# A change to a kernel

A Trainium2 kernel in Tile. Each change is traced through the code before it is run; then its result is given, and at the end why.

## The inputs

From the reference program:

~~~python
D_MODEL = 1024
BATCH = 1
SEQ = 256
DEPTH = 2
NORM_EPS = 1e-6
N_MOD = 6
Q_BLOCK = 128
NEG_INF = -1e30
SSD_HEADS = 16
SSD_HEAD_DIM = 64
SSD_INNER = SSD_HEADS * SSD_HEAD_DIM
SSD_STATE = 128
SSD_GROUPS = 2
SSD_CONV = 4
SSD_CONV_CH = SSD_INNER + 2 * SSD_GROUPS * SSD_STATE
SSD_CHUNK = 128
MLA_HEADS = 8
MLA_Q_RANK = 384
MLA_KV_RANK = 256
MLA_NOPE = 64
MLA_ROPE = 32
MLA_V = 64
ROPE_THETA = 10000.0
GLA_HEADS = 4
GLA_DK = 128
GLA_DV = 256
GLA_GATE_RANK = 16
GLA_GATE_NORM = 16.0
GLA_CHUNK = 64
NSA_HEADS = 8
NSA_GROUPS = 2
NSA_HEAD_DIM = 64
NSA_CMP_BLOCK = 32
NSA_CMP_STRIDE = 16
NSA_CMP_HIDDEN = 256
NSA_SEL_BLOCK = 64
NSA_N_SEL = 16
NSA_WINDOW = 512
NSA_FORCE = 1e4
FFN_HIDDEN = -(-8 * D_MODEL // (3 * 256)) * 256
L0_SIZES = (SSD_INNER, SSD_CONV_CH, SSD_HEADS, MLA_Q_RANK, MLA_KV_RANK, MLA_ROPE)
L0_IN = sum(L0_SIZES)
L0_CAT = SSD_INNER + MLA_HEADS * MLA_V
L1_IN = sum(L1_SIZES)
L1_CAT = GLA_HEADS * GLA_DV + NSA_HEADS * NSA_HEAD_DIM
DEPTH_2 = 1
def setup_inputs(seed=0):
    out = dict(first_inputs(seed))
    for name, value in second_inputs(seed + 1).items():
        if name != "x":
            out[name + "_2"] = value
    return out
def setup_inputs(seed=0):
    import zlib
    import numpy as np
    out = dict(_drawn_inputs(seed))
    spreads = {}
    factors = {'l0_conv_b': 5.803,
     'l0_d_skip': 2.888,
     'l0_q_a_norm_g': 8.0,
     'l0_kv_a_norm_g': 3.098,
     'l1_ada_b': 2.788,
     'l1_b_gk': 8.0,
     'l1_cmp_pos': 3.804,
     'norm_mix_g_2': 8.0,
     'gmlp_norm_g_2': 8.0,
     'norm_xa_g_2': 8.0,
     'norm_mem_g_2': 8.0,
     'norm_ffn_g_2': 47.104,
     'final_g_2': 32.277}
    for name, (base, spread) in spreads.items():
        noise = np.random.default_rng([zlib.crc32(name.encode()), seed]).standard_normal(out[name].shape)
        drawn = base * np.exp(spread * noise) if base else spread * noise
        out[name] = jnp.asarray(drawn.astype(out[name].dtype))
    for name, factor in factors.items():
        out[name] = (out[name] * factor).astype(out[name].dtype)
    return out
~~~

## The kernel

This version passes the check below. Parts that the changes do not touch are left out, as marked.

~~~python
import contextlib
import math
import numpy as np
import concourse.bass as bass
import concourse.tile as tile
from concourse import mybir
F32 = mybir.dt.float32
F32R = mybir.dt.float32r
B06 = mybir.dt.bfloat16
F16 = mybir.dt.float16
I32 = mybir.dt.int32
U32 = mybir.dt.uint32
# ... lines 13 to 16 left out
T = 256
NEG = -1e30
# ... lines 19 to 157 left out
def tile_kernel(tc, A, out, tap=None, stop=None):
    nc = tc.nc
    V, S, G, PE = nc.vector, nc.scalar, nc.gpsimd, nc.tensor
# ... lines 161 to 163 left out
    with contextlib.ExitStack() as ctx:
# ... lines 165 to 168 left out
        def ps_at(shape, dt=F32, name="at"):
            return pp.tile(shape, dt, name=name, tag="at", bufs=4)
        def ps_lo(shape, dt=F32, name="lo"):
            return pp.tile(shape, dt, name=name, tag="lo", bufs=2)
        def accs():
            return [[f([128, 512], name="acc") for _ in range(2)] for f in (ps_lo, ps_at)]
# ... lines 175 to 183 left out
        def load(src):
# ... lines 185 to 190 left out
            with pinned():
                S.activation(wh[:, :n], w[:, :n], AF.Copy)
# ... lines 193 to 202 left out
        def mm3(ps, lh, rh, start, stop):
            PE.matmul(ps, lh[0], rh[0], start=start, stop=False, skip_group_check=True)
            PE.matmul(ps, lh[0], rh[1], start=False, stop=False, skip_group_check=True)
            PE.matmul(ps, lh[1], rh[0], start=False, stop=stop, skip_group_check=True)
        def mm3s(ps, pairs, start, stop):
            for i, (lh, rh) in enumerate(pairs):
                PE.matmul(ps, lh[0], rh[0], start=start and i == 0, stop=False, skip_group_check=True)
                PE.matmul(ps, lh[1], rh[0], start=False, stop=False, skip_group_check=True)
            for i, (lh, rh) in enumerate(pairs):
                PE.matmul(ps, lh[0], rh[1], start=False, stop=stop and i == len(pairs) - 1, skip_group_check=True)
        def sl(p, *i):
            return (p[0][(slice(None),) + i], p[1][(slice(None),) + i])
        def lin_b(src, u0, n, h, nk, kper, cper, evac, bank=None):
# ... lines 216 to 234 left out
        def lin_a(src, u0, h, nk, kper, N, evac, between=None):
# ... lines 236 to 247 left out
        def split(dst, src, i=None):
            S.activation(dst[0], src, AF.Copy)
            return V.tensor_tensor(dst[1], src, dst[0], op=ALU.subtract).ins
# ... lines 251 to 255 left out
        def pair(pool, shape, name, bufs=None):
            return (pool.tile(shape, F32R, name=name + "h", tag=name + "h", bufs=bufs),
                    pool.tile(shape, F32R, name=name + "l", tag=name + "l", bufs=bufs))
# ... lines 259 to 264 left out
        def tail(acc, parts, post, between=None):
            turns = []
            for tb in range(2):
                for half in range(2):
                    for i, (a, w) in enumerate(parts):
                        mm_t(acc, a, w, tb, half, False, i == len(parts) - 1)
                turns.append(post(acc[tb], tb))
            for tb, f in enumerate(turns):
# ... lines 273 to 276 left out
        def lin_k(src, pool, chunks, post, turn, pre, keep=3, begun=None):
# ... lines 278 to 280 left out
            for k, get in enumerate(chunks):
                if k < len(begun):
                    a, w = begun[k]
                    split([t[:, 128:] for t in a], get()[:, 128:])
# ... lines 285 to 287 left out
                a = pair(pool, [128, T], "a", bufs=keep)
                split(a, get())
# ... lines 290 to 304 left out
        it = cst.tile([128, 128], I32, name="it")
        G.iota(it, pattern=[[1, 128]], base=0, channel_multiplier=-1)
        ident = cst.tile([128, 128], F32, name="ident")
        V.tensor_scalar(ident, it, 0.0, None, op0=ALU.is_equal)
        identb = cst.tile([128, 128], B06, name="identb")
        V.tensor_copy(identb, ident)
# ... lines 311 to 313 left out
        cb = cst.tile([128, 256], B06, name="cb")
        V.memset(cb[:, :128], 0.0)
        V.tensor_scalar(cb[:, 128:], it, 0.0, NEG, op0=ALU.is_gt, op1=ALU.mult)
        def rms_steps(groups, n, out, eng=None, apart=False):
            ng = len(groups)
            first, sums = True, []
            for g, parts in enumerate(groups):
                sum_ = None
                for i, a in enumerate(parts):
# ... lines 323 to 334 left out
            ps = ps_at([128, 2, ng], name="ss")
            for g, sum_ in enumerate(sums):
                for tb in range(2):
                    PE.matmul(ps[:, tb, g:g + 1], sum_[:, tb * 128:tb * 128 + 128], ones[:, :1],
                              start=first, stop=True, skip_group_check=True)
# ... lines 340 to 344 left out
            for g in range(ng):
                o = ps_at([128, T], name="rstd")
# ... lines 347 to 351 left out
        def rsqrt(r, ss, scale):
            v, y, a = r[:, 0], r[:, 1], r[:, 2]
            V.tensor_scalar(v, ss, scale, EPS, op0=ALU.mult, op1=ALU.add)
# ... lines 355 to 360 left out
        def transpose(ps, src, ident_=None):
            n = src.shape[0]
            PE.transpose(ps, src, ident[:n, :n])
        def norm(src, out, n=1024, pin=False, between=None, eng=None):
            m = len(src)
            t = pools.hp.tile([128, 8], F32, name="nw", tag="nw", bufs=6)
            for i, a in enumerate(src):
# ... lines 368 to 391 left out
        def rows(cols):
            gr = early.tile([128, 2, 512], F32, name="gr", tag="gr", bufs=1)
            for half in range(2):
                p = ps_at([128, 4, 128], name="gr")
# ... lines 396 to 399 left out
                S.activation(gr[:, half], p.rearrange("p a b -> p (a b)"), AF.Copy)
            return gr
        def postnorm(y, gr, tb, n, t):
# ... lines 403 to 405 left out
            def scale(half):
                if half == 0:
                    V.tensor_tensor(t[:, half], y[half], gr[:, half], op=ALU.mult)
            norm(y, r, pin=True, between=scale)
            if tb in (1,):
# ... lines 411 to 414 left out
                def late():
                    for half, xh in enumerate(halves(x, tb)):
                        V.scalar_tensor_tensor(xh, t[:, half], r, xh, op0=ALU.mult, op1=ALU.add)
                return lambda: (n.turn(tb, halves(x, tb), (t, d)), late())
            for half, xh in enumerate(halves(x, tb)):
# ... lines 420 to 424 left out
        class raw:
            def __init__(self, hpool, gain, shift=None, ps=None):
                self.W = T + 2 if shift is not None else T
                self.gain, self.ps = gain, ps or (lambda tb: (ps_at, ps_lo)[tb])
                self.h = [t[:, :, :self.W] for t in pair(hpool, [128, 8, T + 2], "h", bufs=1)]
                self.r = hpool.tile([128, T], F32, name="hr", tag="hr", bufs=1)
                self.tok = hpool.tile([128, 2], F32, name="ht", tag="ht", bufs=1)
                if shift is not None:
                    split((self.h[0][:, :, T:], self.h[1][:, :, T:]), shift[:, :, None].to_broadcast([128, 8, 2]))
            def turn(self, tb, src=None, more=None):
# ... lines 435 to 437 left out
                for half, p in enumerate(ps):
                    for e in range(4):
                        cols = slice(e * 128, e * 128 + 128)
                        if more:
                            PE.matmul(p[:, e], src[half][:, cols], ident, start=e == 0, stop=False,
                                      skip_group_check=True)
                        else:
                            transpose(p[:, e], src[half][:, cols])
                for half, p in enumerate(ps):
                    for e in range(4):
                        if more:
                            PE.matmul(p[:, e], more[0][:, half, e * 128:e * 128 + 128], more[1], start=False,
                                      stop=e == 3, skip_group_check=True)
                for half, p in enumerate(ps):
                    for c in range(4 * half, 4 * half + 4):
                        S.activation(self.h[0][:, c, s], p[:, c % 4], AF.Copy, scale=self.gain[:, c:c + 1])
# ... lines 454 to 463 left out
            def spread(self):
                o = ps_at([128, T], name="rstd")
# ... lines 466 to 469 left out
                S.activation(self.r, o, AF.Copy)
            def fin(self, pool, dst, ps, func=AF.Identity, scale=1.0):
# ... lines 472 to 474 left out
                V.tensor_scalar(b, ps[:, T:T + 1], scale, None, op0=ALU.mult)
                P = slice(0, dst.shape[0])
                S.activation(dst, t[P], func, bias=b[P], scale=scale)
# ... lines 478 to 509 left out
        def side_by_side(held, mats, wait=False):
# ... lines 511 to 513 left out
            for i, m in enumerate(mats):
# ... lines 515 to 518 left out
        def attend(ap, heads, full=False, first=True, last=True, gate=None, held=None, wait=False):
            w, m = 512 if full else 384, len(heads)
            rng = [(0, 256), (256, 512)] if full else [(0, 128), (128, 384)]
            def front():
                ss = [ps_at([128, w], name="sc") for _ in heads]
                nm = ap.tile([128, 4, m], F32, name="nm", tag="nm", bufs=4)
                for qb, (a, e) in enumerate(rng):
                    for s, (q, k, _, _, bias) in zip(ss, heads):
                        PE.matmul(s[:, a:e], q[:, qb * 128:qb * 128 + 128], k if full or qb else k[:, :128],
                                  start=qb == 0, stop=full, skip_group_check=True)
                if not full:
                    for s, (_, _, _, _, bias) in zip(ss, heads):
                        PE.matmul(s[:, 0:128], identb, bias[:, 128:256], start=False, stop=True, skip_group_check=True)
                        PE.matmul(s[:, 128:384], identb, bias, start=False, stop=True, skip_group_check=True)
                Ps = [ap.tile([128, w], F32, name="P", tag="P", bufs=3) for _ in heads]
                for i, s in enumerate(ss):
                    for qb, (a, e) in enumerate(rng):
                        V.tensor_reduce(nm[:, qb, i:i + 1], s[:, a:e], AX.X, ALU.max, negate=True)
                for i, s in enumerate(ss):
                    for qb, (a, e) in enumerate(rng):
                        S.activation(Ps[i][:, a:e], s[:, a:e], AF.Exp, bias=nm[:, qb, i:i + 1],
# ... lines 540 to 543 left out
                for i, P in enumerate(Ps):
                    for qb, (a, e) in enumerate(rng):
                        V.tensor_scalar(P[:, a:e], P[:, a:e], nm[:, qb, i:i + 1], None, op0=ALU.mult)
                return Ps
            def back(Ps):
                mats = []
                for P, (_, _, v, o, _) in zip(Ps, heads):
                    pt = ps_at([128, w], name="pt")
# ... lines 552 to 555 left out
                    S.activation(PT, pt, AF.Copy)
                    def one(v=v, o=o, PT=PT):
                        PE.matmul(o(), v[0], PT[:, 0:256], start=first, stop=False, skip_group_check=True)
                    def two(v=v, o=o, PT=PT):
                        t, a, e = (o(), 256, 512) if full else (o()[:, 128:256], 256, 384)
                        PE.matmul(t, v[1], PT[:, a:e], start=False, stop=last, skip_group_check=True)
                    mats.append([one, two])
                h = held if held is not None else []
                for i, mm in enumerate(mats):
# ... lines 565 to 579 left out
        def layer0():
            with contextlib.ExitStack() as ctx0:
                h = [t[:, :, :T] for t in pair(early, [128, 8, T + 2], "h", bufs=1)]
# ... lines 583 to 589 left out
                for half in range(2):
                    p = ps_at([128, 512], name="pc")
# ... lines 592 to 595 left out
                def tokens(tb):
                    nc.sync.dma_start(x[:, tb], A["x"][:, tb])
                    norm(halves(x, tb), r0[:, tb:tb + 1])
                    for half in range(2):
                        S.activation(halves(xr, tb)[half], halves(x, tb)[half], AF.Copy, scale=r0[:, tb:tb + 1])
                        p = ps_at([128, 4, 128], name="xt")
                        for e in range(4):
                            transpose(p[:, e], halves(xr, tb)[half][:, e * 128:e * 128 + 128])
                        S.activation(xn[:, 4 * half:4 * half + 4, tb * 128:tb * 128 + 128], p, AF.Copy)
                row = [ps_lo([1, 512], name="row") for _ in range(2)]
                def shift(k):
# ... lines 607 to 611 left out
                    if k == 7:
                        p = ps_at([128, 8], name="prow")
                        for half in range(2):
                            S.activation(crow[:, 512 * half:512 * half + 512], row[half], AF.Copy)
                        for k in range(8):
                            PE.matmul(p[:, k:k + 1], crow[:, 128 * k:128 * k + 128], ones[:1, :1],
                                      start=k == 0, stop=k == 7, skip_group_check=True)
                        V.tensor_tensor(mod[0][:, 0:8], p, vec("ada_b0", 0, 8), op=ALU.add)
                def scale(k):
# ... lines 621 to 626 left out
                for i, f in enumerate("PDPDPDPDPDPDPDPD"):
# ... lines 628 to 634 left out
                    else:
                        scale(id_)
                        id_ += 1
                ahead(A["w0"][4])
                for k in range(8):
                    b = mod[0][:, k:k + 1]
                    S.activation(xn[:, k], xn[:, k], AF.Copy, scale=der[0][:, k:k + 1])
                    S.activation(h[0][:, k], xn[:, k], AF.Identity, bias=b)
                    V.scalar_tensor_tensor(h[1][:, k], xn[:, k], b, h[0][:, k], op0=ALU.add, op1=ALU.subtract)
                st.close()
                P0 = ctx0.enter_context(tpool(name="l0", bufs=1))
                Q = opened("l0q", side="right")
                Q0 = Q.pool
                xbc = P0.tile([128, 12, T], F32, name="xbc")
                misc = P0.tile([128, T], F32, name="misc")
                qa = Q0.tile([128, 3, T], F32, name="qa")
                kva = Q0.tile([128, 2, T], F32, name="kva")
                zs = P0.tile([128, 8, T], F32, name="zs")
                om = P0.tile([128, 4, T], F32, name="om")
                lo, hi = slice(64, 96), slice(96, 128)
                def conv(c, ps):
                    rw = Q0.tile([128, T + 3], F32, name="rw", tag="rw", bufs=2)
                    V.memset(rw[:, 0:3], 0.0)
                    S.activation(rw[:, 3:], ps, AF.Copy)
                    t = Q0.tile([128, T], F32, name="ct", tag="ct", bufs=2)
                    S.activation(t, ps, AF.Identity, scale=vec("conv_w", 4 * c + 3), bias=vec("conv_b", c))
                    for j in range(3):
                        V.scalar_tensor_tensor(t, rw[:, j:j + T], vec("conv_w", 4 * c + j), t,
                                               op0=ALU.mult, op1=ALU.add)
                    S.activation(xbc[:, c], t, AF.Silu)
                todo = [(0, (2 + i // 8,), (i % 8,)) for i in range(24)]
                def fill(n, pool, bufs=2):
                    for _ in range(n):
                        if todo:
                            ada(*todo.pop(0), pool, bufs)
                lin_b(A["w0"], 4, 1, h, 8, 8, 1, lambda c, ps: S.activation(misc, ps, AF.Copy))
                for c in range(4):
                    lin_b(A["w0"], c, 1, h, 8, 8, 1, lambda _, ps: conv(8 + c, ps))
                db = P0.tile([128, 2, 16], F32, name="db")
                for j, n in enumerate(("dtb", "alog")):
                    nc.scalar.dma_start(db[:, j], bass.AP(tensor=A[n].tensor, offset=A[n].offset, ap=[[0, 128], [1, 16]]))
                u = P0.tile([128, 5, 2, 16], F32, name="dtw")
                dtt = P0.tile([128, 2, 2, 16], F32, name="dtt")
                for tb in range(2):
                    p = ps_at([128, 16], name="tr")
                    transpose(p, misc[:16, tb * 128:tb * 128 + 128])
                    V.tensor_tensor(u[:, 0, tb], p, db[:, 0], op=ALU.add)
                S.activation(u[:, 1], u[:, 0], AF.Abs)
                S.activation(u[:, 1], u[:, 1], AF.Exp, scale=-1.0)
                S.activation(db[:, 1], db[:, 1], AF.Exp)
                V.tensor_scalar(u[:, 2], u[:, 1], 1.0, None, op0=ALU.add)
                S.activation(u[:, 3], u[:, 2], AF.Ln)
                V.tensor_scalar(u[:, 4], u[:, 2], -1.0, None, op0=ALU.add)
                V.tensor_tensor(u[:, 4], u[:, 1], u[:, 4], op=ALU.subtract)
                V.reciprocal(u[:, 1], u[:, 2])
                V.tensor_tensor(u[:, 4], u[:, 4], u[:, 1], op=ALU.mult)
                V.tensor_tensor(u[:, 3], u[:, 3], u[:, 4], op=ALU.add)
                V.scalar_tensor_tensor(dtt[:, 0], u[:, 0], 0.0, u[:, 3], op0=ALU.max, op1=ALU.add)
                V.scalar_tensor_tensor(dtt[:, 1], dtt[:, 0], -1.0, db[:, 1][:, None, :].to_broadcast([128, 2, 16]),
# ... lines 694 to 702 stand in the diff
                nc.scalar.dma_start(pi_[R], bass.AP(tensor=A["pos"].tensor, offset=A["pos"].offset,
                                                    ap=[[0, 128], [1, T]]))
                V.tensor_copy(rt[R, 0], pi_[R])
                V.tensor_scalar(rt[R, 0], rt[R, 0], vec("inv")[R], None, op0=ALU.mult)
                MAGIC = 12582912.0
                C1, C2 = 6.28125, 0.0019350051879882812
                C3 = 2 * math.pi - C1 - C2
                for dst, ph in ((2, math.pi / 2), (3, 0.0)):
                    V.tensor_scalar(rt[R, 1], rt[R, 0], 1.0 / (2 * math.pi), ph / (2 * math.pi),
                                    op0=ALU.mult, op1=ALU.add)
                    V.tensor_scalar(rt[R, dst], rt[R, 1], MAGIC, None, op0=ALU.add)
                    V.tensor_scalar(rt[R, 1], rt[R, dst], -MAGIC, None, op0=ALU.add)
                    V.scalar_tensor_tensor(rt[R, dst], rt[R, 1], -C1, rt[R, 0], op0=ALU.mult, op1=ALU.add)
                    V.scalar_tensor_tensor(rt[R, dst], rt[R, 1], -C2, rt[R, dst], op0=ALU.mult, op1=ALU.add)
                    V.scalar_tensor_tensor(rt[R, dst], rt[R, 1], -C3, rt[R, dst], op0=ALU.mult, op1=ALU.add)
                    V.tensor_scalar(rt[R, dst], rt[R, dst], ph, math.pi, op0=ALU.add, op1=ALU.min)
                    V.tensor_scalar(rt[R, 1], rt[R, dst], -math.pi, None, op0=ALU.max)
                    S.activation(rt[R, dst], rt[R, 1], AF.Sin)
                V.tensor_scalar(rt[R, 3], rt[R, 3], vec("ropesign")[R], None, op0=ALU.mult)
                for c in range(3):
                    lin_b(A["w0"], 13 + c, 1, h, 8, 8, 1, lambda _, ps: S.activation(qa[:, c], ps, AF.Copy))
                    fill(0, Q0)
                for c in range(2):
                    lin_b(A["w0"], 16 + c, 1, h, 8, 8, 1, lambda _, ps: S.activation(kva[:, c], ps, AF.Copy))
                    fill(0, Q0)
                ST = P0.tile([128, 2, 384], F32, name="ST")
                for g in range(2):
                    p = ps_at([128, 384], name="sst")
# ... lines 731 to 739 stand in the diff
                    out = []
                    yield from rms_steps([[src[:, c] for c in range(n)]], 128 * n, out)
                    for c in range(n):
                        t = Q0.tile([128, T], F32, name="qt", tag="ct", bufs=2)
                        V.scalar_tensor_tensor(t, src[:, c], vec(gain, c), out[0], op0=ALU.mult, op1=ALU.mult)
                        split(sl(dst, c), t)
                steps = [normed(qa, 3, "q_a_g", qn), normed(kva, 2, "kv_a_g", kn)]
                xd = P0.tile([128, 2, 1024], F32, name="xd", tag="xd", bufs=1)
                def to_xd(c):
                    p = ps_at([128, 256], name="xtr")
                    for tb in range(2):
                        transpose(p[:, tb * 128:tb * 128 + 128], xbc[:, c, tb * 128:tb * 128 + 128])
                    for tb in range(2):
                        V.tensor_tensor(xd[:, tb, 128 * c:128 * c + 128].rearrange("p (e d) -> p e d", e=2),
                                        p[:, tb * 128:tb * 128 + 128].rearrange("p (e d) -> p e d", e=2),
                                        dtt[:, 0, tb, 2 * c:2 * c + 2][:, :, None].to_broadcast([128, 2, 64]), op=ALU.mult)
                q = P0.tile([96, 8, T], F32, name="q")
                sc = 96.0 ** -0.5
                def rope_to(dst, src, scale):
                    t = Q0.tile([128, T], F32, name="rp", tag="rp", bufs=2)
                    V.scalar_tensor_tensor(dst, src[lo], scale, rt[lo, 2], op0=ALU.mult, op1=ALU.mult)
                    V.scalar_tensor_tensor(t[lo], src[hi], scale, rt[hi, 3], op0=ALU.mult, op1=ALU.mult)
                    V.tensor_tensor(dst, dst, t[lo], op=ALU.add)
                qp = {}
                def evq(c, ps):
                    g, c = 4 * (c // 4), c % 4
                    if c < 2:
                        for e in range(2):
                            S.activation(q[:64, g + 2 * c + e], ps[64 * e:64 * e + 64], AF.Copy, scale=sc)
                        return
                    t = Q0.tile([128, T], F32, name="rp", tag="rp", bufs=2)
                    V.scalar_tensor_tensor(t, ps, sc, rt[:, c], op0=ALU.mult, op1=ALU.mult)
                    if c == 2:
                        qp[g] = t
                        return
                    V.tensor_tensor(t, t, qp[g], op=ALU.add)
                    for i in range(4):
                        S.activation(q[64:96, g + i], t[32 * i:32 * i + 32], AF.Copy)
                kT = P0.tile([96, 8, T], F32, name="kT")
                rope_to(kT[64:96, 0], misc, 1.0)
                S.activation(kT[64:96, 1:], kT[64:96, 0:1].to_broadcast([32, 7, T]), AF.Copy)
                wk = []
                def keys(c):
                    if not wk:
                        wk.append(wload(A["wkvb"][0]))
                    ps = ps_mm([128, T])
                    for k in range(2):
                        mm3(ps, sl(wk[0], k, slice(c * 128, c * 128 + 128)), sl(kn, k), k == 0, k == 1)
                    for e in range(2):
                        S.activation(kT[:64, 2 * c + e], ps[64 * e:64 * e + 64], AF.Copy)
                v = P0.tile([128, 2, 512], F32, name="v")
                def vlin():
                    lin_a(A["wkvb"], 1, kn, 2, 2, 512, lambda tb, ps: S.activation(v[:, tb], ps, AF.Copy))
                qs, ks = (4, 5, 6, 6), (4, 5, 6, 7)
                for c in range(8):
                    lin_b(A["w0"], 5 + c, 1, h, 8, 8, 1, lambda _, ps: conv(c, ps))
                    for j in range(2):
                        if c in ((0, 1, 2), (1, 2, 3))[j]:
                            next(steps[j], None)
                    if c > 0:
                        to_xd(c - 1)
                    for u in [i for i in range(4) if qs[i] == c]:
                        lin_b(A["wqb"], u, 1, qn, 3, 3, 2, lambda e, ps: evq(2 * u + e, ps), bank=ps_lo)
                    for u in [i for i in range(4) if ks[i] == c]:
                        keys(u)
                    if c == 7:
                        vlin()
                    fill(1, Q0)
                to_xd(7)
                for u in [i for i in range(4) if ks[i] == 8]:
                    keys(u)
                Q.close()
                W0 = ctx0.enter_context(tpool(name="l0w", bufs=2))
                y = xbc
                py = {}
                def ssm_norm(g):
                    out = []
                    yield from rms_steps([[y[:, 4 * g + i:4 * g + i + 2] for i in (0, 2)]], 512, out, V if g else None, apart=True)
                    for k in range(4 * g, 4 * g + 4):
                        V.scalar_tensor_tensor(y[:, k], y[:, k], vec("ssm_g", k), out[0], op0=ALU.mult, op1=ALU.mult)
                ssm = [ssm_norm(g) for g in range(2)]
                hs, hm = [], []
                def silu(g):
                    S.activation(zs[:, 4 * g:4 * g + 4], zs[:, 4 * g:4 * g + 4], AF.Silu)
                def ssd_head(hh):
                    c, e, g = hh // 2, hh % 2, hh // 8
# ... lines 826 to 842 stand in the diff
                                lin_b(A["w0"], 18 + c, 1, h, 8, 8, 1, lambda _, ps: S.activation(zs[:, c], ps, AF.Copy))
                        if hh == 9:
                            silu(0)
                        return E
                    def back(E):
                        o = lambda: py[c]()[e * 64:e * 64 + 64]
                        side_by_side(hs, [
                            lambda: PE.matmul(o(), xd[:, 0, hh * 64:hh * 64 + 64], E[:, :256], start=True, stop=False,
                                              skip_group_check=True),
                            lambda: PE.matmul(o()[:, 128:], xd[:, 1, hh * 64:hh * 64 + 64], E[:, 256:], start=False,
                                              stop=True, skip_group_check=True)], e == 0)
                        if e:
                            V.scalar_tensor_tensor(y[:, c], xbc[:, c], vec("dskip", c), py[c](),
                                                   op0=ALU.mult, op1=ALU.add)
                            if c == 4:
                                V.tensor_tensor(y[:, 0:4], y[:, 0:4], zs[:, 0:4], op=ALU.mult)
                        if hh in (10, 12, 13, 15):
                            next(ssm[0], None)
                    return front, back
                po = {}
                def mla_head(hh):
                    c, e = hh // 2, hh % 2
                    if e == 0:
                        po[c] = lazy(lambda: ps_lo([128, T], name="po"))
                    job = attend(W0, [(q[:, hh], kT[:, hh], [v[:, b, hh * 64:hh * 64 + 64] for b in range(2)],
                                       lambda: po[c]()[e * 64:e * 64 + 64], cb)], held=hm, wait=e == 0)
                    if e:
                        job = after(job, lambda: S.activation(om[:, c], po[c](), AF.Copy))
                    return job
                grs = []
                jobs = []
                for hh in range(8):
                    if hh == 3:
                        jobs.append((lambda: grs.append(rows(der[0][:, 8:16])), lambda _: None))
                    jobs += [ssd_head(2 * hh), mla_head(hh), ssd_head(2 * hh + 1)]
                pipe(jobs, 4)
                silu(1)
                V.tensor_tensor(y[:, 4:8], y[:, 4:8], zs[:, 4:8], op=ALU.mult)
                ks_ = [8, 9, 10, 0, 1, 2, 3, 11, 4, 5, 6, 7]
                def part(i):
                    if i in (0, 2, 3, 6):
                        next(ssm[1], None)
                    k = ks_[i]
                    return om[:, k - 8] if k >= 8 else y[:, k]
                gr = grs[0]
                n = raw(early, der[0][:, 16:24], mod[0][:, 24:32])
                pt = P0.tile([128, 2, 2, 512], F32, name="pt", tag="xd", bufs=1)
                lin_k(lambda k: A["wo0"][ks_[k]], W0, [lambda i=i: part(i) for i in range(12)],
                      lambda y, tb: postnorm(y, gr, tb, n, pt), None,
# ... lines 892 to 897 left out
        def ffn(l):
            with tpool(name=f"ffn{l}", bufs=2) as F:
# ... lines 900 to 902 left out
                def unit(j):
                    def front():
                        bank = ps_at if j == 1 else ps_mm
                        pg, pu = bank([128, T + 2]), bank([128, T + 2])
                        for u, ps in enumerate((pg, pu)):
# ... lines 908 to 914 left out
                        S.activation(g, g, AF.Silu, bias=bg)
                        V.tensor_tensor(up, pu[:, :T], n.r, op=ALU.mult)
                        V.scalar_tensor_tensor(g, up, pu[:, T:T + 1], g, op0=ALU.add, op1=ALU.mult)
                        a = pair(F, [128, T], "a", bufs=4)
                        mark = split(a, g)
                        with tc.issue_after(mark):
# ... lines 921 to 929 left out
                m = raw(F, vec("norm_mem"), ps=lambda tb: ps_at)
# ... lines 931 to 958 left out
                def memory(i):
# ... lines 960 to 967 left out
                    if i == 3:
                        for tb in range(2):
                            S.activation(mt[:, tb], pss()[tb], AF.Copy, scale=m.tok[:, tb:tb + 1])
# ... lines 971 to 983 left out
        def layer1():
            with contextlib.ExitStack() as ctx1:
# ... lines 986 to 1002 left out
                for c in range(4):
                    lin_b(A["w1"], 1 + c, 1, h, 8, 8, 1, lambda _, ps: n1.fin(W1, gk[:, c], ps),
                          bank=ps_at if c == 1 else ps_mm)
                la = W1.tile([128, 4, T], F32, name="la", tag="g4", bufs=2)
                bcum = P1.tile([128, 4, T], F32, name="bcum", tag="bcum", bufs=1)
                for c in range(4):
                    p = ps_at([128, T], name="pla")
                    PE.matmul(p, wg2[:, c * 128:c * 128 + 128], misc[:16], start=True, stop=True)
                    S.activation(la[:, c], p, AF.Identity, bias=vec("b_gk", c))
                lt = W1.tile([128, 4, T], F32, name="lt", tag="g4", bufs=2)
                S.activation(lt, la, AF.Abs)
                S.activation(lt, lt, AF.Exp, scale=-1.0)
                S.activation(lt, lt, AF.Ln, bias=1.0)
                V.scalar_tensor_tensor(la, la, 0.0, lt, op0=ALU.min, op1=ALU.subtract)
                V.tensor_scalar(la, la, 1.0 / 16.0, None, op0=ALU.mult)
                for c in range(4):
                    V.tensor_tensor_scan(bcum[:, c], ones[:, :1].to_broadcast([128, T]), la[:, c], 0.0, op0=ALU.mult, op1=ALU.add)
                tap("bcum", bcum)
                gt = P1.tile([128, 2, 24], F32, name="gt")
                for tb in range(2):
                    p = ps_at([128, 64], name="tr1")
                    transpose(p, misc[:, tb * 128:tb * 128 + 128])
                    S.activation(gt[:, tb], p[:, 32:56], AF.Exp, scale=-1.0)
# ... lines 1026 to 1029 left out
                V.tensor_tensor(gb[:, 0], gb[:, 0], vec("rowvalid")[:, None, :].to_broadcast([128, 8, 2]), op=ALU.mult)
                lin_b(A["w1"], 5, 4, h, 8, 8, 1,
                      lambda c, ps: n1.fin(W1, gq[:, c], ps, scale=128.0 ** -0.5))
                def evz(c, ps):
                    z = W1.tile([128, T], F32, name="z", tag="ev2", bufs=2)
                    n1.fin(W1, z, ps)
                    for g in range(2):
                        S.activation(Z[c][:64, g], z[64 * g:64 * g + 64], AF.Copy)
                        S.activation(Z[c][64:, g, :T - 1], z[64 * g:64 * g + 64, 1:], AF.Copy)
                def evt(dst):
                    def ev(c, ps):
                        z = W1.tile([128, T], F32, name="z", tag="ev2", bufs=2)
                        n1.fin(W1, z, ps)
                        p = ps_at([128, 2, 128], name="ptk")
                        for tb in range(2):
                            transpose(p[:, tb], z[:, tb * 128:tb * 128 + 128])
                        S.activation(dst[:, :, c * 128:c * 128 + 128], p, AF.Copy)
                    return ev
                lin_b(A["w1"], 9, 2, h, 8, 8, 1, evz)
                with pinned():
# ... lines 1050 to 1055 left out
                    V.tensor_scalar(mk[:, 7], it, 0.0, None, op0=ALU.is_ge)
# ... lines 1057 to 1065 left out
                    V.tensor_scalar(dist[:, :128], it, -128.0, None, op0=ALU.add)
                    V.tensor_scalar(dist[:, 128:], it, 0.0, NEG, op0=ALU.is_gt, op1=ALU.mult)
                    V.tensor_tensor(dist[:, 128:], dist[:, 128:], it, op=ALU.add)
                    ab = P1.tile([128, 8, 256], B06, name="ab")
# ... lines 1070 to 1076 left out
                    V.tensor_scalar(cd, cdi, 0.0, NEG, op0=ALU.is_gt, op1=ALU.mult)
# ... lines 1078 to 1091 left out
                def prepare(n):
                    zb = W1.tile([128, 16, 30], F32, name="zb", tag="zb", bufs=1)
                    for g in range(2):
                        zsrc = bass.AP(tensor=Z[n].tensor, offset=Z[n][:, g].offset,
                                       ap=[list(Z[n][:, g].ap[0]), [2, 16], [16, 15]])
                        V.tensor_tensor(zb[:, :, 15 * g:15 * g + 15], zsrc,
                                        vec("cmp_pos")[:, :, None].to_broadcast([128, 16, 15]), op=ALU.add)
                    S.activation(zz[:, :, 0:30], zb, AF.Copy)
                    S.activation(zz[:, :, 30:32], zb[:, :, 0:2], AF.Copy)
                    V.tensor_tensor(zz[:, :, 32:62], zb, zz[:, :, 0:30], op=ALU.subtract)
                def multiply(n):
                    ph = cmp[n] = ps_at([62, 256], name="ph")
                    for ku in range(4):
                        w = wload(A[f"wc{'kv'[n]}1"][:, 4 * ku:4 * ku + 4])
                        for k in range(4):
                            kk = 4 * ku + k
                            PE.matmul(ph, zz[:, kk, :62], w[0][:, k], start=kk == 0, stop=False,
                                      skip_group_check=True)
                            PE.matmul(ph[:30], zz[:, kk, :30], w[1][:, k], start=False, stop=kk == 15,
                                      skip_group_check=True)
                def finish(n):
# ... lines 1113 to 1115 left out
                    S.activation(hs, cmp[n][32:62], AF.Copy)
                    V.tensor_tensor(hs, hs, cmp[n][:30], op=ALU.add)
                    S.activation(hs, hs, AF.Silu)
                    pT = ps_at([128, 2, 2, 15], name="pT")
                    for c in range(2):
                        transpose(pT[:, c].rearrange("p g n -> p (g n)"), hs[:, c * 128:c * 128 + 128])
                    for c in range(2):
                        V.tensor_copy(hid[:, c, :, :, :15], pT[:, c][:, :, None, :].to_broadcast([128, 2, 4, 15]))
                    for g in range(2):
                        if n == 0:
                            p = ps_at([128, 16], name="pc")
# ... lines 1127 to 1130 left out
                        else:
                            p = ps_at([128, 64], name="pc")
# ... lines 1133 to 1137 left out
                Q = lambda c: lin_b(A["w1"], 13 + c, 1, h, 8, 8, 1, lambda _, ps: n1.fin(W1, nq[:, c], ps, scale=0.125))
# ... lines 1139 to 1142 left out
                def scores():
                    p = ps_at([128, 2, 4, 2, 16], name="psc")
                    for i in range(4):
                        for qb in range(2):
                            PE.matmul(p[:, qb, i], nq[:, i, qb * 128:qb * 128 + 128], kc,
                                      start=i + qb == 0, stop=True, skip_group_check=True)
# ... lines 1149 to 1152 left out
                    V.tensor_tensor(cdh, cdh, nmc[:, 0][:, :, :, None].to_broadcast([128, 2, 8, 16]), op=ALU.subtract)
                    S.activation(Pc[:, :, :, :15], cdh[:, :, :, :15], AF.Exp)
# ... lines 1155 to 1157 left out
                    V.tensor_tensor(Pc, Pc, nmc[:, 0][:, :, :, None].to_broadcast([128, 2, 8, 32]), op=ALU.mult)
                def turned():
                    for g in range(2):
                        p = ps_at([128, T], name="pct")
# ... lines 1162 to 1168 left out
                def merge(level, qq, kk):
                    for b in range(2):
                        p = ps_at([128, 4, 128], name="pA")
# ... lines 1172 to 1175 left out
                        V.copy_predicated(dst, lower[level][:, None, :].to_broadcast([128, 4, 128]), p)
                def level(li):
# ... lines 1178 to 1180 left out
                    def front():
                        E = W1.tile([128, 4, T], F32, name="Eg", tag="g4", bufs=2)
                        bv, E3, qv, kv, qEv, kEv = [cut(t) for t in (bcum, E, gq, gk, qE, kE)]
                        ref = bv[:, :, m - 1:m].to_broadcast([128, 4 * n, m])
                        V.tensor_tensor(E3[:, :, m:], bv[:, :, m:], ref, op=ALU.subtract)
                        V.tensor_tensor(E3[:, :, :m], ref, bv[:, :, :m], op=ALU.subtract)
                        S.activation(E, E, AF.Exp)
                        return E
                    def back(E):
                        bv, E3, qv, kv, qEv, kEv = [cut(t) for t in (bcum, E, gq, gk, qE, kE)]
# ... lines 1191 to 1194 left out
                        else:
                            p = ps_at([128, 4, 128], name="pA")
# ... lines 1197 to 1200 left out
                def heads(i, br, po):
# ... lines 1202 to 1206 left out
                    def rest():
                        for g in range(2):
                            PE.matmul(po()[R[g]], VC[:, g, i], PcT[:, g], start=False, stop=True, skip_group_check=True)
                        S.activation(cat[:, i], po(), AF.Copy)
# ... lines 1211 to 1214 left out
                def gla(hh):
                    if hh % 2 == 0:
                        yg["ss"] = W1.tile([128, 4, 4], F32, name="gss", tag="gss", bufs=2)
                    p = yg[hh] = ps_at([128, 2, 256], name="pgo")
                    cols = slice(hh * 256, hh * 256 + 256)
                    PE.matmul(p[:, 0], AT[:, hh, 0:128], gv[:, 0, cols], start=True, stop=False, skip_group_check=True)
                    PE.matmul(p[:, 1], AT[:, hh, 128:256], gv[:, 0, cols], start=False, stop=False,
                              skip_group_check=True)
                    PE.matmul(p[:, 1], AT[:, hh, 256:384], gv[:, 1, cols], start=False, stop=True,
                              skip_group_check=True)
# ... lines 1225 to 1228 left out
                def gla_norm(hh):
                    ss = yg["ss"]
                    rsqrt(ss, ss[:, 3], 1.0 / 256)
                    for i in range(2):
                        p = yg[hh + i]
                        t = yg[hh + i] = W1.tile([128, 2, 256], F32, name="yg", tag="yg", bufs=2)
                        for tb in range(2):
                            S.activation(t[:, tb], p[:, tb], AF.Copy, scale=ss[:, 1, 2 * i + tb:2 * i + tb + 1])
                def gla_turn(hh):
                    p = ps_at([128, 2, T], name="pgt")
# ... lines 1239 to 1289 left out
        def mix2():
            with contextlib.ExitStack() as ctx2:
# ... lines 1292 to 1307 left out
                def rot(c, ps):
# ... lines 1309 to 1311 left out
                    p = ps_at([128, T], name="rot")
# ... lines 1313 to 1323 left out
                lin_a(A["w2v"], 0, h, 8, 2, 512,
                      lambda tb, ps: S.activation(v[:, tb], ps, AF.Copy, scale=n2.tok[:, tb:tb + 1]))
                lin_a(A["w2v"], 4, h, 8, 2, 512,
                      lambda tb, ps: S.activation(gvv[:, tb], ps, AF.Gelu_apprx_tanh, scale=n2.tok[:, tb:tb + 1]))
# ... lines 1328 to 1336 left out
                oa = pair(P2, [128, 4, T], "oa")
                jobs = []
                for c in range(4):
# ... lines 1340 to 1343 left out
                    jobs.append(after(job, lambda po=po, c=c: split(sl(oa, c), po())))
# ... lines 1345 to 1352 left out
                G.affine_select(ws, ws, pattern=[[0, 8], [1, 128]], compare_op=ALU.is_ge, fill=0.0, base=0,
# ... lines 1354 to 1365 left out
                ob = pair(P2, [128, 4, T], "ob")
                for c in range(4):
                    p = ps_at([128, T], name="pz")
# ... lines 1369 to 1374 left out
                    V.tensor_tensor(t.rearrange("p (a b) -> p a b", a=2), p.rearrange("p (a b) -> p a b", a=2),
                                    bs[:, c][:, None, :].to_broadcast([128, 2, 128]), op=ALU.add)
                    V.tensor_tensor(t, t, gu[:, c], op=ALU.mult)
                    split(sl(ob, c), t)
                mg = [PM.tile([128, 8, T], F32R, name="mg", tag=f"mg{i}", bufs=1) for i in range(2)]
                for j in range(4):
                    wa = wload(A["wpa"][j])
                    wb = wload(A["wpb"][j])
                    for cc in range(2):
                        c = 2 * j + cc
                        cols = slice(cc * 128, cc * 128 + 128)
                        pa, pb = [(ps_mm, ps_at)[c % 2]([128, T]) for _ in range(2)]
# ... lines 1387 to 1393 left out
                        split(sl(mg, c), ga[:, c])
# ... lines 1395 to 1429 left out
        def cross():
            with tpool(name="xa", bufs=1) as P3, tpool(name="xaw", bufs=2) as W3:
# ... lines 1432 to 1435 left out
                o3 = pair(P3, [128, 4, T], "o3")
# ... lines 1437 to 1442 left out
                def head(hh):
                    po = lazy(lambda: ps_at([128, T], name="po3"))
                    job = attend(W3, [(q[:, hh], mk_[:, hh], [mv[:, b, hh * 128:hh * 128 + 128] for b in range(2)],
                                       po, None)], full=True)
                    return after(job, lambda: split(sl(o3, hh), po()))
# ... lines 1448 to 1458 left out
        def peer():
            with contextlib.ExitStack() as ctx4:
# ... lines 1461 to 1468 left out
                h = pair(H4.pool, [128, 8, T], "h")
# ... lines 1470 to 1476 left out
                for tb, d in enumerate(ds):
                    s = slice(tb * 128, tb * 128 + 128)
                    for half in range(2):
                        p = ps_at([128, 4, 128], name="xt")
                        for e in range(4):
                            PE.matmul(p[:, e], halves(x, tb)[half][:, e * 128:e * 128 + 128], d, start=True, stop=True)
                        for c in range(4 * half, 4 * half + 4):
                            S.activation(h[0][:, c, s], p[:, c % 4], AF.Copy, scale=vec("norm_ffn", c))
# ... lines 1485 to 1509 left out
                def route(hh):
                    qc = []
                    for p in range(2):
                        q = W4.tile([128, T], F32, name="qc", tag="qc", bufs=2)
                        lin_b(A["pq"], 2 * hh + p, 1, h, 8, 8, 1, lambda c, ps: S.activation(q, ps, AF.Copy))
# ... lines 1515 to 1517 left out
                        for tb in range(2):
                            ps = ps_at([128, 128], name="ps")
                            PE.matmul(ps, q[:, tb * 128:tb * 128 + 128], sk, start=True, stop=True)
                            s = W4.tile([128, 2, 128], F32, name="s", tag="s", bufs=2)
                            S.activation(s[:, 0], ps, AF.Copy)
# ... lines 1523 to 1526 left out
                    for tb in range(2):
                        cand = W4.tile([128, 2, 256], F32, name="cand", tag="cand", bufs=2)
                        V.tensor_tensor(cand[:, 0].rearrange("p (a b) -> p a b", a=16),
                                        v16[:, tb, 0][:, :, None].to_broadcast([128, 16, 16]),
                                        v16[:, tb, 1][:, None, :].to_broadcast([128, 16, 16]), op=ALU.add)
# ... lines 1532 to 1536 left out
                    for tb, (cand, tv, tp) in enumerate(picks):
# ... lines 1538 to 1542 left out
                        for p in range(2):
                            eq = cand[:, p].rearrange("p (a b) -> p a b", a=16)
                            V.tensor_tensor(eq, tf[:, p][:, :, None].to_broadcast([128, 16, 16]),
                                            r16[:, None, :].to_broadcast([128, 16, 16]), op=ALU.is_equal)
                            V.tensor_tensor(eq, eq, f16[:, tb, p][:, None, :].to_broadcast([128, 16, 16]),
# ... lines 1548 to 1577 left out
                V.tensor_tensor(g, g, sm[:, :, :, None].to_broadcast([128, 2, 8, 16]), op=ALU.subtract)
                S.activation(g, g, AF.Exp)
# ... lines 1580 to 1582 left out
                V.tensor_tensor(g, g, sm[:, :, :, None].to_broadcast([128, 2, 8, 16]), op=ALU.mult)
# ... lines 1584 to 1588 left out
                for tb in range(2):
                    p = ps_at([128, 3, 128], name="ptr")
# ... lines 1591 to 1598 left out
                V.tensor_copy(rb, ri[:, :, None].to_broadcast([128, 128, 2]))
# ... lines 1600 to 1606 left out
                def group(t0):
                    def front():
                        oh = W4.tile([128, 4, 2, 128, 2], F16, name="oh", tag="oh", bufs=3)
                        of = ib[:, t0 // 4]
                        V.tensor_tensor(oh[:, 0:2].rearrange("p e q i t -> p (e q) i t"),
                                        rb[:, None].to_broadcast([128, 4, 128, 2]),
                                        of[:, 0:2].rearrange("p e q t -> p (e q) t")[:, :, None]
                                        .to_broadcast([128, 4, 128, 2]), op=ALU.is_equal)
                        V.tensor_tensor(oh[:, 2], oh[:, 0], of[:, 2][:, :, None].to_broadcast([128, 2, 128, 2]),
                                        op=ALU.mult)
                        for t in range(4):
                            at = slice(t0 + t, t0 + t + 1)
                            S.activation(oh[:, 3, t // 2, :, t % 2], oh[:, 0, t // 2, :, t % 2], AF.Copy,
                                         scale=iT[:, 2, at])
                        return oh
                    def back(oh):
                        n = done[0]
                        p = ps_at([128, 4, 128], name="pg")
# ... lines 1625 to 1629 left out
                        if n < 128:
                            S.activation(av[:, :, n:], p[:, :, n:], AF.Copy)
# ... lines 1632 to 1636 left out
                def begin(j):
# ... lines 1638 to 1641 left out
                    a = pair(begun[0], [128, T], "a", bufs=3)
                    split([t[:, :128] for t in a], act[:, j, :128])
# ... lines 1644 to 1647 left out
                for j, at in reversed(list(enumerate((64, 64, 64)))):
# ... lines 1649 to 1660 left out
                def close(acc, tb):
# ... lines 1662 to 1664 left out
                    for half, xh in enumerate(halves(x2, tb)):
                        gain = fg[:, 512 * half:512 * half + 512]
                        if tb == 0:
                            S.activation(xh, xh, AF.Copy, scale=ry[:, 0:1])
# ... lines 1669 to 1712 left out
~~~

## The check

Each version is built for the chip and then run in the instruction-level simulator with its race detector on. The run must end, and the outputs must be finite and agree with the reference within bounds. A version can fail by a data race, a semaphore race, a deadlock, NaN or inf, wrong values, a read of memory that it has not written, or a refusal by the build. The simulator fills memory that was never written with NaN and refuses most reads of bytes that still belong to an earlier tile. Tile gives a tile its slot at its first write; tiles of one tag take their slots in the order in which the code first writes them, while other ready work may be reordered; a deadlock over slots is found when the kernel is built.

## Change 1, to the kernel above

~~~diff
--- before.py
+++ after.py
@@ -694,9 +694,18 @@
                                        op0=ALU.mult, op1=ALU.mult)
                 strict = P0.tile([128, 128], F32, name="strict")
                 V.tensor_scalar(strict, it, 0.0, None, op0=ALU.is_lt)
-                UO = P0.tile([128, 256], F32, name="UO")
-                V.tensor_scalar(UO[:, :128], it, 0.0, None, op0=ALU.is_ge)
-                V.memset(UO[:, 128:], 1.0)
+                UO = P0.tile([128, 128], F32, name="UO")
+                V.tensor_scalar(UO, it, 0.0, None, op0=ALU.is_ge)
+                UOr = P0.tile([128, 128], F32R, name="UOr")
+                V.tensor_copy(UOr, UO)
+                dta = pair(P0, [128, 2, 16], "dta")
+                split(dta, dtt[:, 1])
+                cum = P0.tile([128, 3, 16], F32, name="cum")
+                p = ps_at([128, 3, 16], name="cum")
+                for i, (m, tb) in enumerate(((UO, 0), (UO, 1), (strict, 0))):
+                    PE.matmul(p[:, i], m, dtt[:, 1, tb], start=i == 0, stop=True, skip_group_check=True)
+                V.tensor_scalar(cum[:, 0:2], p[:, 0:2], -1.0, None, op0=ALU.mult)
+                V.tensor_copy(cum[:, 2], p[:, 2])
                 rt = Q0.tile([128, 4, T], F32, name="rt")
                 pi_ = rt[:, 1].bitcast(I32)
                 R = slice(0, 128)
@@ -731,9 +740,9 @@
                     Bg, Cg = xbc[:, 8 + g], xbc[:, 10 + g]
                     PE.matmul(p[:, :256], Bg[:, :128], Cg, start=True, stop=True)
                     PE.matmul(p[:, 256:], Bg[:, 128:], Cg[:, 128:], start=True, stop=True)
-                    V.tensor_tensor(ST[:, g, 0:128], p[:, 0:128], UO[:, :128], op=ALU.mult)
+                    V.tensor_tensor(ST[:, g, 0:128], p[:, 0:128], UO, op=ALU.mult)
                     V.tensor_copy(ST[:, g, 128:256], p[:, 128:256])
-                    V.tensor_tensor(ST[:, g, 256:384], p[:, 256:384], UO[:, :128], op=ALU.mult)
+                    V.tensor_tensor(ST[:, g, 256:384], p[:, 256:384], UO, op=ALU.mult)
                 qn = pair(Q0, [128, 3, T], "qn")
                 kn = pair(Q0, [128, 2, T], "kn")
                 def normed(src, n, gain, dst):
@@ -826,17 +835,17 @@
                     if e == 0:
                         py[c] = lazy(lambda: ps_lo([128, T], name="py"))
                     def front():
-                        p = ps_at([128, 384], name="seg")
-                        L = W0.tile([128, 2, 128], F32, name="Lm", tag="Lm", bufs=4)
+                        p = ps_at([128, T], name="seg")
                         for tb in range(2):
-                            S.activation(L[:, tb], strict, AF.Copy, scale=dtt[:, 1, tb, hh:hh + 1])
-                        PE.matmul(p[:, 0:256], L[:, 0], UO, start=True, stop=False)
-                        PE.matmul(p[:, 128:256], dtt[:, 1, 1, hh:hh + 1].to_broadcast([128, 128]), UO[:, :128],
-                                  start=False, stop=True)
-                        PE.matmul(p[:, 256:384], L[:, 1], UO[:, :128], start=True, stop=True)
+                            for i in range(2):
+                                PE.matmul(p[:, tb * 128:tb * 128 + 128],
+                                          dta[i][:, tb, hh:hh + 1].to_broadcast([128, 128]), UOr,
+                                          start=tb + i == 0, stop=i == 1, skip_group_check=True)
                         E = W0.tile([128, 384], F32, name="E", tag="E", bufs=5)
-                        S.activation(E, p, AF.Exp)
-                        mark = V.tensor_tensor(E, E, ST[:, g], op=ALU.mult)
+                        for i, (src, j) in enumerate(((0, 0), (1, 2), (1, 1))):
+                            S.activation(E[:, 128 * i:128 * i + 128], p[:, 128 * src:128 * src + 128], AF.Exp,
+                                         bias=cum[:, j, hh:hh + 1])
+                        mark = V.scalar_tensor_tensor(E, E, 1.0, ST[:, g], op0=ALU.min, op1=ALU.mult)
                         with tc.issue_after(mark.ins):
                             fill(2 if hh % 2 else 1, W0)
                             if e == 0:
~~~

### Trace

1. The hunks.
- Hunk 1: `UO` shrinks from [128,256] to [128,128] and its ones half goes. New in `P0`: `UOr` (F32R copy of `UO`), pair `dta` [128,2,16] (F32R split of `dtt[:, 1]`), `cum` [128,3,16]. A PSUM tile `cum` of tag "at" takes three matmuls, and two VectorE evacuations follow.
- Hunk 2: `UO[:, :128]` becomes `UO` in the two `ST` masks.
- Hunk 3: `seg` shrinks from 384 to 256 columns; `L` (tag "Lm") goes. Four F32R matmuls with a broadcast `dta` as stationary operand replace three F32 ones. Three Exp with a `cum` bias replace one, and the product with `ST` gains a `min` with 1.0.

2. Masks. The iota has step 1 along the free dim and `channel_multiplier=-1`, so `it[p,j] = j - p`. `UO[p,j] = 1` for j ≥ p, and `strict[p,j] = 1` for j < p. Hunk 2 reads the same 128 values as before, so `ST` is unchanged. No printed line reads `UO[:, 128:]` any more.

3. The old meaning of E. Write a_k for `dtt[:, 1, tb, hh]`. It is `dtt[:, 0]` (a softplus, positive) times -1 times `db[:, 1]` (an Exp, positive), so a_k ≤ 0. `L[k,m] = a_k` for m < k.
- Columns 0:128: the sum of a0_k over m < k ≤ j. For j < m the sum is empty, giving 0 and exp = 1.
- Columns 128:256: the sum of a0_k over k > m, plus the sum of a1_k over k ≤ j.
- Columns 256:384: as the first block, with a1.
Every old exponent was ≤ 0.

4. The `cum` matmuls. `out = lhsT.T @ rhs` with `lhsT = m`, `rhs = dtt[:, 1, tb]` of shape [128,16].
- i=0: p[m,0,h] = sum over k ≤ m of a0_k, called C0[m].
- i=1: p[m,1,h] = C1[m].
- i=2: p[m,2,h] = sum over k > m of a0_k, called S0[m].
The tile is 48 fp32, within one bank. Does `start=i == 0` leave groups 1 and 2 accumulating onto stale data? The Trainium skill, page "PSUM — Partial Sum Buffer", states that the first flagged matmul clears the written-bits over the whole bank for the quadrants it writes. It also states that later matmuls on disjoint columns then overwrite. All three write 128 partitions, at columns 0:16, 16:32 and 32:48, so each overwrites. Then `cum[:,0] = -C0`, `cum[:,1] = -C1`, `cum[:,2] = S0`. All 48 columns are written before `front` reads them. Each evacuation has one PSUM input on VectorE.

5. Slot for PSUM `cum`. Tag "at" has `bufs=4`. The tile is written, read twice and released within the same lines, and it depends only on `dtt`, `UO` and `strict`, all written above it. No wait cycle arises.

6. The `seg` matmuls for one head.
- (tb 0, i 0): start, columns 0:128, hi part.
- (0,1): adds the lo part, since those bits are set.
- (1,0): no start, columns 128:256, bits clear, overwrites.
- (1,1): adds.
With `lhsT[k,m] = a_k` for all m and `rhs = UOr`, p[m, tb*128+j] = C_tb[j] on every partition. Matmuls complete in program order on TensorE, so the flags act in this order. hh = 0, 7 and 15 index `dta[i][:, tb, hh:hh+1]` inside 16.

7. Operand legality. Both operands are F32R. `UOr` is produced by `V.tensor_copy` and holds 0 and 1 only. `dta[0]` is written by ScalarE and `dta[1]` by VectorE through `split`, and both cover [128,2,16]. Is a step-0 stationary operand legal in F32R? The step-0 dim is a free dim and partitions come from dim 0, which respects the operand rule. For float32r with a zero step, the Trainium skill does not say. This point stays open and no printed line refuses it.

8. The three Exp.
- i=0: (src 0, j 0) gives exp(C0[j] - C0[m]).
- i=1: (src 1, j 2) gives exp(C1[j] + S0[m]), equal to the old block and ≤ 1.
- i=2: (src 1, j 1) gives exp(C1[j] - C1[m]).
For j ≥ m, blocks 0 and 2 equal the old values up to rounding of the difference of two cumulative sums. All 384 columns of `E` are written. Only ScalarE reads `seg`.

9. The masked triangle. For j < m the exponent in blocks 0 and 2 is now the sum of |a_k| over j < k ≤ m, which is positive. It reaches 127 terms at m = 127, j = 0. fp32 exp overflows near 88.7, so an average |a_k| above 0.7 for any of the 16 heads overflows. |a_k| is dt times exp(alog). The drawing of `dtb` and `alog` is left out. With 16 heads and two blocks, a head with decay above 0.7 a token is likely if exp(alog) reaches several units. In that case `E` holds +inf, or a saturated large value, after the activation.

10. Does the inf survive? `V.scalar_tensor_tensor(E, E, 1.0, ST[:, g], op0=ALU.min, op1=ALU.mult)` takes min(inf, 1.0) = 1.0 first and then multiplies by `ST`, which is 0 there through the `UO` mask. The product is 0 and no inf times 0 arises. The exponent itself is finite, so no NaN enters. The matmuls in `back` read a finite `E`. The inf lives in `E` only between the Exp and this line, and the check demands finite outputs. Whether the simulator stops at an inf written by an activation is not shown.

11. Precision. hi+lo carries a_k to near fp32, and the mask is exact. With cumulative sums of a few hundred, the fp32 error in the difference is about 1e-5 to 1e-4 relative in E. The `min` clips diagonal values just above 1. This is small.

12. Ordering and space. Tile orders the three partial writes of `E` before the VectorE read. Removing `L` removes only its own dependencies, as no manual wait went with it. `mark.ins` still names a VectorE instruction. SBUF in `P0` gains about 0.5 KiB net and `W0` loses 4 KiB of "Lm". During the earlier phase `Q0` is open while `P0` is slightly larger, and the total cannot be formed.

13. Weighing. No race, deadlock or stale read follows from the printed lines, and the values match. Two risks remain: the zero-step F32R stationary operand, on which nothing printed decides, and the overflowing Exp above the diagonal. The riskiest new access is the read of `E` after that Exp. The `op0=ALU.min` line closes it before the mask multiplies. The forecast is a pass, with an inf met on the way as the nearest alternative.

Verdict before the run: it passes the check (chance of passing: 62 in 100).

### Result

The version produced NaN or inf.

~~~text
NonfiniteError: dt.float32@seg_1463_set:[[256, 128], [1, 128]]_acted has 1284 nonfinite elements, 7.8369140625%
~~~

## Trying a fix

Step 9 names the overflow, and step 10 leaves the stop open. 1284 of 128 x 128 results, 7.8369140625%, are nonfinite in one `_acted` block read from `seg_1463`, before `ALU.min` runs. The exponent, not its Exp, must be clamped at 0.

~~~diff
--- before.py
+++ after.py
@@ -844,7 +844,8 @@
                         E = W0.tile([128, 384], F32, name="E", tag="E", bufs=5)
                         for i, (src, j) in enumerate(((0, 0), (1, 2), (1, 1))):
-                            S.activation(E[:, 128 * i:128 * i + 128], p[:, 128 * src:128 * src + 128], AF.Exp,
-                                         bias=cum[:, j, hh:hh + 1])
-                        mark = V.scalar_tensor_tensor(E, E, 1.0, ST[:, g], op0=ALU.min, op1=ALU.mult)
+                            V.tensor_scalar(E[:, 128 * i:128 * i + 128], p[:, 128 * src:128 * src + 128],
+                                            cum[:, j, hh:hh + 1], 0.0, op0=ALU.add, op1=ALU.min)
+                        S.activation(E, E, AF.Exp)
+                        mark = V.tensor_tensor(E, E, ST[:, g], op=ALU.mult)
                         with tc.issue_after(mark.ins):
                             fill(2 if hh % 2 else 1, W0)
~~~

Every exponent is finite and at most 0 before Exp, so each result lies in 0 to 1; masked entries become 1 times 0. Kept entries change only by rounding. No tile is added. `seg` is now read by VectorE alone and `E` is first written there, which shifts the schedule slightly. The remaining risks are the pairing of a pointer scalar with an immediate, and error in the differences of long cumulative sums. Both look smaller than the fault removed. Chance of passing: 85 in 100.

The patched version passed the check.

The run confirms that clamping the exponent at 0 before the Exp cures the fault; nothing ran on a chip. The change's matmuls and `cum` stay, but its `bias=cum[:, j, hh:hh + 1]` gives way to a VectorE add, and its three Exp to one. The cause's "must be clamped at 0" is too strong: adding `NEG` to the masked entries before the Exp, as `attend` does with `cb`, would also keep it finite.

## Why change 1 failed

The deciding rule comes from the message and the check's "NaN or inf": the simulator tests the activation's own result, so the later `op0=ALU.min` never acts. Before the change, `strict` and `UO` formed these exponents, so the masked triangle held an empty sum, 0, and its Exp was 1.

On a chip, the code clips `E` to 1.0 before multiplying by the zero in `ST`, so likely only the checker objects (not run).

The trace in hindsight. Step 9 found the overflow and called it likely if exp(alog) reaches several units. Step 10 set it aside: "The inf lives in `E` only between the Exp and this line, and the check demands finite outputs." That weighs only the final outputs. Step 13 then let `op0=ALU.min` "close" the risk, although step 10 had left open whether an activation's inf stops the run.

The check lists "NaN or inf" as a failure without limiting it to the outputs.

Step 13 says "above the diagonal", but with m as row and j as column the overflow sits at j < m, below it. The open point of step 7 was no fault for the check: the patched version keeps the broadcast `dta` as stationary operand.

To carry over. When a change rewrites a masked exponent as a difference of cumulative sums, compute the sign and size of the Exp argument in the masked region. Where that Exp overflows, a clamp or zero mask applied after it comes too late for a check that tests the activation's own result; where it stays finite, as in the code before the change, a zero mask after it is enough.
